# A change to a kernel

A Trainium2 kernel in Tile. Each change is traced through the code before it is run; then its result is given, and at the end why.

## The inputs

From the reference program:

~~~python
D_MODEL = 1024
BATCH = 1
SEQ = 2048
DEPTH = 1
CTX_LEN = 256
GRID_W = 64
CHUNK = 128
ROWS_PER_CHUNK = CHUNK // GRID_W
GM_HEADS = 8
GM_HEAD_DIM = 128
GM_WIDTH = GM_HEADS * GM_HEAD_DIM
SSD_HEADS = 16
SSD_HEAD_DIM = 64
SSD_WIDTH = SSD_HEADS * SSD_HEAD_DIM
SSD_STATE = 128
SSD_GROUPS = 2
SSD_HPG = SSD_HEADS // SSD_GROUPS
SSD_CONV = 5
SSD_CHUNK = 128
CONV_CH = SSD_WIDTH + 2 * SSD_GROUPS * SSD_STATE
SSD_IN_WIDTH = SSD_WIDTH + CONV_CH + 2 * SSD_HEADS
MIX_WIDTH = GM_WIDTH + SSD_WIDTH
IN_WIDTH = 2 * GM_WIDTH + SSD_IN_WIDTH
FFN_HIDDEN = -(-8 * D_MODEL // (3 * 256)) * 256
N_MOD = 6
EPS = 1e-6
kernel_name = "hybrid_gmlp_ssd_dit_block"
_first_inputs = setup_inputs
_narrow_inputs = setup_inputs
~~~

The reference program's inputs, by name, type and shape:

~~~text
x: float32 [1, 2048, 1024]
c: float32 [1, 1024]
ctx: float32 [1, 256, 1024]
c_ctx: float32 [1024]
w_ada: float32 [1, 1024, 6144]
b_ada: float32 [1, 6144]
norm1_w: float32 [1, 1024]
w_in: float32 [1, 1024, 4640]
gm_norm_w: float32 [1, 1024]
gm_ws: float32 [1, 8, 128, 128]
gm_bs: float32 [1, 8, 128]
conv_w: float32 [1, 5, 1536]
conv_b: float32 [1, 1536]
ssd_A_log: float32 [1, 2, 16]
ssd_dt_bias: float32 [1, 2, 16]
ssd_D: float32 [1, 16]
ssd_norm_w: float32 [1, 1024]
w_out: float32 [1, 2048, 1024]
norm2_w: float32 [1, 1024]
ffn_w13: float32 [1, 1024, 5632]
ffn_w2: float32 [1, 2816, 1024]
final_norm_w: float32 [1024]
~~~

## The kernel

This version passes the check below. Parts that the changes do not touch are left out, as marked.

~~~python
from contextlib import ExitStack
import concourse.bass as bass
import concourse.tile as tile
from concourse import bass_utils, mybir
from concourse._compat import with_exitstack
F32 = mybir.dt.float32
F32R = mybir.dt.float32r
I32 = mybir.dt.int32
AF = mybir.ActivationFunctionType
ALU = mybir.AluOpType
PSUM = bass.MemoryType.PSUM
P = 128
D = 1024
KT = D // P
SEQ = 2048
CTX = 256
NCH = SEQ // P
NCC = CTX // P
TB = 512
BLK = 1024
NH = 16
HD = 64
STR_P = (1, 2, 6, 5, 7, 3, 4)
# ... lines 24 to 30 stand in the diff
NREC = 2
# ... lines 32 to 38 stand in the diff
XBC_ORDER = (8, 10, 9, 11, 0, 1, 2, 3, 4, 5, 6, 7)
HID = 2816
NJ = HID // P
EPS = 1e-6
GELU_C = 0.7978845608028654
GELU_A = 0.044715
U_XBC = 0
U_U = U_XBC + 12
U_V = U_U + 8
U_Z = U_V + 8
U_O = U_Z + 8
U_F = U_O + 16
N_UNITS = U_F + 3 * NJ
V_BADA = 0
V_N1 = 48
V_N2 = 56
V_FN = 64
V_SN = 72
V_GN = 80
V_CB = 88
V_CW = 100
V_N = V_CW + 60
C_LE = 0
C_GT = 128
C_GE = 256
C_LT = 384
C_ID = 512
C_N = 640
R_X = 0
R_B = 512
R_C = 640
R_WF = 768
R_WB = 896
R_N = 1024
@with_exitstack
def kernel_body(ctx: ExitStack, tc: tile.TileContext, xT, ctxp, cc, crow, wad1, wad2, vecs, rows,
                             gmb, wall, wdt, gmw, csts, outT, dbg=None):
    nc = tc.nc
    V, S, G, PE, DMA = nc.vector, nc.scalar, nc.gpsimd, nc.tensor, nc.sync
    keep = ctx.enter_context(tc.tile_pool(name="keep", bufs=1))
    pjs = ctx.enter_context(ExitStack())
    wp = pjs.enter_context(tc.tile_pool(name="wp", bufs=NWP, side="right"))
    ws = pjs.enter_context(tc.tile_pool(name="ws", bufs=2, side="right"))
    ap_ = pjs.enter_context(tc.tile_pool(name="act", bufs=16, side="right"))
    psm = ctx.enter_context(tc.tile_pool(name="psm", bufs=4, space=PSUM))
    pss = ctx.enter_context(tc.tile_pool(name="pss", bufs=4, space=PSUM))
    mix = ctx.enter_context(ExitStack())
    xi = mix.enter_context(tc.tile_pool(name="xin", bufs=NX))
    sp = mix.enter_context(tc.tile_pool(name="sml", bufs=8))
    cst = mix.enter_context(tc.tile_pool(name="cst", bufs=1))
    tpa = mix.enter_context(tc.tile_pool(name="tmpa", bufs=NTMA))
    def tma():
        return tpa.tile([P, 520], F32, name="tma", tag="tma")
    tmp = tma
# ... lines 93 to 113 left out
    x2scr = [tc.dram_tile([P, SEQ], F32, name=f"x2scr{i}") for i in range(8)]
    ascr = [[tc.dram_tile([7, P, TB], F32, name=f"ascr{b}_{i}") for i in range(NJ // 2)] for b in range(2)]
    cscr = {(p, k): tc.dram_tile([P, TB], F32, name=f"cscr{p}_{k}") for p in STR_P[2:] for k in range(4)}
# ... lines 117 to 131 left out
    def ada_load(n):
        for _ in range(n):
            w = actt().bitcast(F32).rearrange("p a b -> p (a b)")
            DMA.dma_start(w, wad1[len(ada_w)])
            ada_w.append(w)
    def ada_mm(nb, rs):
# ... lines 138 to 140 left out
        r = tmp()
        V.tensor_scalar(out=r[0:2, :TB], in0=pr[0:2, :], scalar1=0.5, scalar2=None, op0=ALU.mult)
        rs.append(r)
# ... lines 144 to 149 left out
    def ada_rest(mk):
        sb = []
        for i in range(2):
# ... lines 153 to 156 left out
            sb.append(r)
# ... lines 158 to 175 left out
    def unit(u):
        assert order[upos[1]] == u
        upos[1] += 1
        while upos[0] < min(len(order), upos[1] + PRE):
            fifo.append(load_unit(order[upos[0]]))
            upos[0] += 1
        return fifo.pop(0)
# ... lines 183 to 190 left out
    def mm3(ps, terms, late=False):
        n = len(terms)
        if late:
            for i, (lh, ll, rh, rl) in enumerate(terms):
                PE.matmul(ps, lhsT=lh, rhs=rh, start=(i == 0), stop=False)
                PE.matmul(ps, lhsT=ll, rhs=rh, start=False, stop=False)
            for i, (lh, ll, rh, rl) in enumerate(terms):
                PE.matmul(ps, lhsT=lh, rhs=rl, start=False, stop=(i == n - 1))
            return
        for i, (lh, ll, rh, rl) in enumerate(terms):
# ... lines 201 to 203 left out
    def newton(ms, w):
# ... lines 205 to 209 left out
        for _ in range(3):
# ... lines 211 to 222 left out
    def sq_acc(acc, x, mk, eng=V):
        sq = mk()
        S.activation(sq[:, :TB], x, AF.Square)
        if acc is None:
            return sq
        eng.tensor_tensor(out=acc[:, :TB], in0=acc[:, :TB], in1=sq[:, :TB], op=ALU.add)
        return acc
    def rstd_store(acc, dst, mk):
        ps = smp()
        PE.matmul(ps, lhsT=ones, rhs=acc[:, :TB], start=True, stop=True)
        rb = rstd_of(ps, TB, mk)
        DMA.dma_start(dst, rb[0:1, :TB])
    def stats_x(tb, mk):
        acc = None
        for k in range(KT):
            t = mk()
            DMA.dma_start(t[:, :TB], xT[k * P:(k + 1) * P, tb * TB:(tb + 1) * TB])
            acc = sq_acc(acc, t[:, :TB], mk)
            yield
        yield
        rstd_store(acc, rscr[tb], mk)
# ... lines 244 to 248 left out
    def modulate(xt, rb, dst, eng, a, sh):
        xt, rb = xt[:, :TB], rb[:, :TB]
        hi, lo = dst[:, 0, :], dst[:, 1, :]
        if eng is V:
# ... lines 253 to 260 left out
    def load_h1(tb, rb):
        hs = []
        for k in range(KT):
            t = xin()
            DMA.dma_start(t[:, :TB], xT[k * P:(k + 1) * P, tb * TB:(tb + 1) * TB])
            h = actt()
            modulate(t, rb, h, (G, V)[MOD1[k]], a1[:, k, 0:1], m_sb[:, k, 0:1])
            hs.append(h)
        return hs
    def sum_sq(xs, n, eng=V):
        acc = None
        for x in xs:
            sq = tma()
            S.activation(sq[:, :n], x, AF.Square)
            if acc is not None:
                eng.tensor_tensor(out=acc[:, :n], in0=acc[:, :n], in1=sq[:, :n], op=ALU.add)
            else:
                acc = sq
        ps = smp()
        PE.matmul(ps[:, :n], lhsT=ones, rhs=acc[:, :n], start=True, stop=True)
# ... lines 281 to 285 left out
    for k in range(KT):
        t = xin()
        DMA.dma_start(t[:, :TB], xT[k * P:(k + 1) * P, 2 * TB:3 * TB])
        x2s.append(t[:, :TB])
# ... lines 290 to 293 left out
    for i in range(KT // 2):
        t = wp.tile([P, D], F32R, name="wlo", tag="wlo").bitcast(F32)
        DMA.dma_start(t[:, :2 * NX2], ctxp[i])
        xcs.append(t[:, :2 * NX2])
    x3t = [wp.tile([P, D], F32R, name="whi", tag="whi").bitcast(F32) for _ in range(4)]
    x3s = [x3t[k // 2][:, (k % 2) * TB:(k % 2 + 1) * TB] for k in range(KT)]
    def first_units():
        fifo.append(load_unit(order[upos[0]]))
        upos[0] += 1
    def load_x3():
        for k in range(KT):
            DMA.dma_start(x3s[k], xT[k * P:(k + 1) * P, 3 * TB:4 * TB])
# ... lines 306 to 351 left out
    def dt_block(c0, stat):
        nch = sum(n for n, _ in stat) // P
        dfs = []
        for n, xs in stat:
# ... lines 356 to 359 left out
            df = tmp()
            S.copy(df[0:64, :n], pd[0:64, :n])
            dfs.append((df, n))
# ... lines 363 to 381 left out
        f, b = slice(0, 16), slice(16, 32)
# ... lines 383 to 387 left out
        cs = slice(c0, c0 + nch)
# ... lines 389 to 401 left out
    def conv(raw, ch, n):
        acc = tma()
        S.activation(acc[:, :n], raw[:, 0:n], AF.Identity, scale=cw[:, ch, 0:1], bias=cw[:, ch, 5:6])
        for j in range(1, 5):
            V.scalar_tensor_tensor(out=acc[:, :n], in0=raw[:, j:j + n], scalar=cw[:, ch, j:j + 1], in1=acc[:, :n],
                                   op0=ALU.mult, op1=ALU.add)
        th = tma()
        S.activation(th[:, :n], acc[:, :n], AF.Tanh)
        V.scalar_tensor_tensor(out=acc[:, :n], in0=th[:, :n], scalar=1.0, in1=acc[:, :n], op0=ALU.add, op1=ALU.mult)
        return acc
# ... lines 412 to 421 left out
    def xbc(blk, hs, hc, tail):
        tb0 = blk * 2
        bt = {}
        def convs(ch, raws, rc):
            return (conv(rc, ch, 256) if rc is not None else None), [conv(raws[j], ch, TB) for j in range(2)]
        def finish(ch, oc, os):
            if oc is not None:
                to_tok(oc, 256, 4, ch)
                yield
            for j in range(2):
# ... lines 432 to 437 left out
                if ch >= 10:
# ... lines 439 to 442 left out
                    for c in range(4):
                        cs = slice(c * P, (c + 1) * P)
# ... lines 445 to 452 left out
        def mm_ctx(ch, u, raws, rc):
            hi, lo = u
            psc = mmp()
            cs = slice(256, 258) if ch >= 10 else slice(0, 258)
# ... lines 457 to 462 left out
        def mm_x(ch, u, raws, j, late=False):
            hi, lo = u
            ps = mmp()
            mm3(ps, [(hi[:, k * P:(k + 1) * P], lo[:, k * P:(k + 1) * P], hs[j][k][:, 0, :], hs[j][k][:, 1, :]) for k in range(KT)], late)
            S.copy(raws[j][:, 2:514], ps)
            if j == 0:
                G.tensor_copy(raws[1][:, 0:2], raws[0][:, 512:514])
                if blk == 1:
                    G.tensor_copy(halo[:, ch, :], raws[0][:, 2:4])
            else:
                G.tensor_copy(raws[0][:, 514:516], raws[1][:, 2:4])
                if blk == 1:
# ... lines 475 to 477 left out
        def bufs(ch):
            return [xin() for _ in range(2)], (tmp() if hc is not None and ch < 10 else None)
        pre = {}
        if hc is not None:
            for ch in XBC_ORDER[:NSK]:
                pre[ch] = (unit(U_XBC + ch),) + bufs(ch)
# ... lines 484 to 486 left out
        s1 = s2 = s3 = None
        for ch in XBC_ORDER:
            if s1 is not None:
                s3, s2 = s2, (s1[0],) + convs(*s1)
# ... lines 491 to 494 left out
            else:
                u = unit(U_XBC + ch)
                raws, rc = bufs(ch)
                if hc is not None:
                    mm_ctx(ch, u, raws, rc)
                else:
                    G.memset(raws[0][:, 0:2], 0.0)
                for j in range(2):
                    mm_x(ch, u, raws, j)
                    yield
                    if j == 0 and s3 is not None:
                        yield from finish(*s3)
                        s3 = None
            if s3 is not None:
                yield from finish(*s3)
                s3 = None
            s1 = (ch, raws, rc)
        next(tail)
        s1 = (s1[0],) + convs(*s1)
        yield from finish(*s2)
        next(tail, None)
        yield from finish(*s1)
    def gelu2(ps, mk):
        s = mk()
        S.activation(s[:, :TB], ps, AF.Square, scale=GELU_A ** 0.5)
        V.scalar_tensor_tensor(out=s[:, :TB], in0=s[:, :TB], scalar=1.0, in1=ps, op0=ALU.add, op1=ALU.mult)
        S.activation(s[:, :TB], s[:, :TB], AF.Tanh, scale=GELU_C)
        V.scalar_tensor_tensor(out=s[:, :TB], in0=s[:, :TB], scalar=1.0, in1=ps, op0=ALU.add, op1=ALU.mult)
        return s
    def stat_terms(hs, c, us, off):
        j, cc_ = divmod(c, 4)
        cs = slice(cc_ * P, (cc_ + 1) * P)
        r = []
        for k in range(KT):
            hi, lo = us[k // 2]
            fs = slice((k % 2) * TB, (k % 2 + 1) * TB)
            r.append((hs[j][k][:, 0, cs], hs[j][k][:, 1, cs], hi[:, fs], lo[:, fs]))
        return r
    def proj_u(blk, hs):
        for h0 in range(0, 8, 2):
            us = [unit(U_U + h0), unit(U_U + h0 + 1)]
            for j in range(2):
                ts_ = slice((blk * 2 + j) * TB, (blk * 2 + j + 1) * TB)
                for i, (hi, lo) in enumerate(us):
                    m = tmp()
                    DMA.dma_start(m[:, :TB], mscr[h0 + i][:, ts_])
                    ps = mmp()
                    mm3(ps, [(hi[:, k * P:(k + 1) * P], lo[:, k * P:(k + 1) * P], hs[j][k][:, 0, :], hs[j][k][:, 1, :]) for k in range(KT)])
# ... lines 543 to 549 stand in the diff
            for h in range(4):
                hd = hh * 4 + h
                gw = sp.tile([P, 2, P], F32, name="gw", tag="gw", bufs=2)
                DMA.dma_start(gw[:, 0, :], gmw[:, hd * P:(hd + 1) * P])
                DMA.dma_start(gw[:, 1, :], gmb[:, hd * P:(hd + 1) * P].broadcast_to([P, P]))
                ps = smp()
                for c in range(4):
                    PE.matmul(ps[:, c * P:(c + 1) * P], lhsT=vh[c][:, h * P:(h + 1) * P], rhs=gw[:, 0, :], start=True, stop=True)
                m = tmp()
                V.scalar_tensor_tensor(out=m[:, :TB].rearrange("p (c x) -> p c x", x=P), in0=ps.rearrange("p (c x) -> p c x", x=P),
                                       scalar=vec[:, V_GN + hd:V_GN + hd + 1], in1=gw[:, 1:2, :].broadcast_to([P, 4, P]),
                                       op0=ALU.mult, op1=ALU.add)
                DMA.dma_start(mscr[hd][:, ts_], m[:, :TB])
        prev = None
        for hh in range(2):
            us = [unit(U_V + hh * 4 + i) for i in range(4)]
            for j in range(2):
                vh = []
                for c in range(4):
                    ps = mmp()
                    mm3(ps, stat_terms(hs, j * 4 + c, us, 0))
                    v = gelu2(ps, xin)
                    sq = tmp()
                    ms = sml()[:, :4]
                    for h in range(4):
                        S.activation(sq[:, h * P:(h + 1) * P], v[:, h * P:(h + 1) * P], AF.Square, accum_out=ms[:, h:h + 1])
                    V.tensor_scalar(out=ms, in0=ms, scalar1=1.0 / P, scalar2=4 * EPS, op0=ALU.mult, op1=ALU.add)
                    r = newton(ms, 4)
                    V.tensor_tensor(out=v[:, :TB].rearrange("p (a b) -> p a b", b=P), in0=v[:, :TB].rearrange("p (a b) -> p a b", b=P),
                                    in1=bc(r.rearrange("p (a o) -> p a o", o=1), P), op=ALU.mult)
# ... lines 580 to 589 stand in the diff
            for c in range(8):
                ps = mmp()
                mm3(ps, stat_terms(hs, c, us, 0))
                t = tmp()
# ... lines 594 to 600 stand in the diff
        V.tensor_tensor(out=xd[:, :TB].rearrange("p (a b) -> p a b", b=HD),
                        in0=rc[:, R_X:R_X + TB].rearrange("p (a b) -> p a b", b=HD),
                        in1=bc(ddt[:, ci, o:o + 8].rearrange("p (a o) -> p a o", o=1), HD), op=ALU.mult)
        ps = smp()
        PE.matmul(ps, lhsT=rc[:, R_B:R_B + P], rhs=xd[:, :TB], start=True, stop=True)
        return ps
    def state_step(pool, rc, g, ci, d, h):
        ps = state_in(rc, g, ci, d)
        if h is None:
            hn = pool.tile([P, TB], F32, name=f"h{d}{g}", tag=f"h{d}{g}")
            V.tensor_copy(hn, ps)
            return hn
        o = d * 16 + g * 8
        t = tma()
        V.tensor_tensor(out=t[:, :TB].rearrange("p (a b) -> p a b", b=HD), in0=h.rearrange("p (a b) -> p a b", b=HD),
                        in1=bc(tot[:, ci, o:o + 8].rearrange("p (a o) -> p a o", o=1), HD), op=ALU.mult)
        V.tensor_tensor(out=h, in0=t[:, :TB], in1=ps, op=ALU.add)
        return h
    hst = {}
    def load_rec(pool, ci, g, full):
        rc = pool.tile([P, R_N], F32, name="rec_sb", tag="rec_sb")
        w = R_N if full else R_C
        DMA.dma_start(rc[:, :w], rec[ci // 4][g][ci % 4][:, :w])
        return rc
    def ssd_ctx(rp, hp):
        for g in range(2):
            c0, c1 = load_rec(rp, 16, g, False), load_rec(rp, 17, g, False)
            for d, order in ((0, ((16, c0), (17, c1))), (1, ((17, c1), (16, c0)))):
                h = None
                for ci, rc in order:
                    h = state_step(hp, rc, g, ci, d, h)
                hst[(d, g)] = h
                yield
    def ssd_bwd(rp, hp, chunks):
        for c in chunks:
            for g in range(2):
                DMA.dma_start(hscr[c][:, g * TB:(g + 1) * TB], hst[(1, g)])
# ... lines 638 to 644 stand in the diff
        return {"rc": load_rec(rp, c, g, True)}
    def y_seg(st, c, g):
        rc = st["rc"]
        Gt = []
        for q in range(2):
            h0 = g * 8 + q * 4
            fb, bb = tma()[:, :TB], tma()[:, :TB]
            o = ((c % 4) * 32 + h0) * P
            DMA.dma_start(fb, fscr[c // 4][:, o:o + TB].broadcast_to([P, TB]))
            DMA.dma_start(bb, fscr[c // 4][:, o + 16 * P:o + 16 * P + TB].broadcast_to([P, TB]))
            A = tma()[:, :TB]
            for e in range(4):
                es = slice(e * P, (e + 1) * P)
                h = h0 + e
                S.activation(bb[:, es], bb[:, es], AF.Identity, bias=nacs[:, c, h:h + 1])
                V.scalar_tensor_tensor(out=fb[:, es], in0=fb[:, es], scalar=acs[:, c, h:h + 1], in1=bb[:, es], op0=ALU.subtract, op1=ALU.min)
                S.activation(A[:, es], rc[:, R_WF:R_WF + P], AF.Copy, scale=dt_sb[:, c, h:h + 1])
                V.scalar_tensor_tensor(out=A[:, es], in0=rc[:, R_WB:R_WB + P], scalar=dt_sb[:, c, 16 + h:17 + h], in1=A[:, es], op0=ALU.mult, op1=ALU.add)
# ... lines 663 to 669 stand in the diff
            G.tensor_tensor(out=h3(xd), in0=h3(rc[:, R_X:R_X + TB]), in1=hv(ddt[:, c, g * 8:g * 8 + 8]), op=ALU.mult)
            st["xd"] = xd
# ... lines 672 to 678 stand in the diff
        py, pf, pb = smp(), smp(), smp()
        PE.matmul(pf, lhsT=rc[:, R_C:R_C + P], rhs=h, start=True, stop=True)
        PE.matmul(pb, lhsT=rc[:, R_C:R_C + P], rhs=hb, start=True, stop=True)
        for e in range(8):
            PE.matmul(py[:, e * HD:(e + 1) * HD], lhsT=Gt[e // 4][:, (e % 4) * P:(e % 4 + 1) * P],
                      rhs=rc[:, R_X + e * HD:R_X + (e + 1) * HD], start=True, stop=True)
# ... lines 685 to 691 stand in the diff
            G.tensor_tensor(out=h3(h), in0=h3(h), in1=hv(tot[:, c, g * 8:g * 8 + 8]), op=ALU.mult)
            V.tensor_tensor(out=h, in0=h, in1=pS, op=ALU.add)
        V.tensor_tensor(out=ya, in0=ya, in1=yb, op=ALU.add)
# ... lines 695 to 713 stand in the diff
            for i in range(4):
                PE.transpose(out=ps[:, i * P:(i + 1) * P], in_=ys[g][:, i * P:(i + 1) * P], identity=ident)
            t = tma()[:, :TB]
# ... lines 717 to 723 stand in the diff
        st[0] = y_load(rp, *its[0])
        yield from y_seg(st[0], *its[0])
        st[1] = y_load(rp, *its[1])
        ys, ms, norm, store = [], None, None, None
        for i, (c, g) in enumerate(its):
            if i + 1 < len(its):
                yield from y_seg(st[i + 1], *its[i + 1])
            if norm is not None:
                yield from y_norm(*norm[:2])
                norm, store = None, (norm[0], norm[2])
            if g == 0:
                ys, ms = [], sml()[:, :2]
            y = yield from y_out(st.pop(i), c, g, ms)
            ys.append(y)
            if i + 2 < len(its):
                st[i + 2] = y_load(rp, *its[i + 2])
            if store is not None and g == 0:
                yield from y_store(*store)
                store = None
            if g == 1:
                norm = (ys, ms, c)
        yield from y_norm(*norm[:2])
        yield from y_store(norm[0], norm[2])
    def load_mix(tb, half):
        hj = []
        for k in range(KT):
            t = xin()
            if half == 0:
                DMA.dma_start(t[:, :TB], gmscr[k][:, tb * TB:(tb + 1) * TB])
                sn = 0.5
            else:
                DMA.dma_start(t[:, :TB], sscr[tb][k * P:(k + 1) * P, :])
                sn = vec[:, V_SN + k:V_SN + k + 1]
            a = actt()
            S.activation(a[:, 0, :], t[:, :TB], AF.Copy, scale=sn)
            V.scalar_tensor_tensor(out=a[:, 1, :], in0=t[:, :TB], scalar=sn, in1=a[:, 0, :].bitcast(F32), op0=ALU.mult, op1=ALU.subtract)
            hj.append(a)
        return hj
# ... lines 762 to 767 stand in the diff
                ts_ = slice((blk * 2 + j) * TB, (blk * 2 + j + 1) * TB)
                for i, (hi, lo) in enumerate(us):
# ... lines 770 to 801 stand in the diff
        done = set()
        while len(done) < len(live):
            for i, l in enumerate(live):
                if i in done:
                    continue
                l[2] += l[1] if main[0] is not None else 1
                while l[2] >= 1:
                    l[2] -= 1
                    try:
                        next(l[0])
                    except StopIteration:
                        done.add(i)
                        break
    def chain(*gens):
        for g in gens:
            yield from g
    cctx = ExitStack()
    cp = cctx.enter_context(tc.tile_pool(name="ctxp", bufs=1))
    hcp = [cp.tile([P, 2, 2, NX2], F32R, name=f"hc{k}") for k in range(KT // 2)]
    hc = [hcp[k // 2][:, k % 2, :, :] for k in range(KT)]
    hs = [[], []]
    def put(x, dst, n, a, sh):
        S.activation(dst[:, 0, n], x, AF.Identity, scale=a, bias=sh)
        G.tensor_scalar(out=x, in0=x, scalar1=a, scalar2=sh, op0=ALU.mult, op1=ALU.add)
        V.tensor_tensor(out=dst[:, 1, n], in0=x, in1=dst[:, 0, n].bitcast(F32), op=ALU.subtract)
    for k in range(KT):
        h = actt()
        put(x2s[k], h, slice(0, TB), a1[:, k, 0:1], m_sb[:, k, 0:1])
        hs[0].append(h)
    for i, t in enumerate(xcs):
        ks = slice(2 * i, 2 * i + 2)
        t3 = t.rearrange("p (a b) -> p a b", a=2)
        for k in range(2):
            V.scalar_tensor_tensor(out=t3[:, k, 0:CTX], in0=t3[:, k, 0:CTX], scalar=a1[:, 2 * i + k, 1:2], in1=rbc[:, 0:CTX], op0=ALU.mult, op1=ALU.mult)
            V.tensor_scalar(out=t3[:, k, 0:CTX], in0=t3[:, k, 0:CTX], scalar1=m_sb[:, 2 * i + k, 1:2], scalar2=None, op0=ALU.add)
        V.tensor_tensor(out=t3[:, :, CTX:NX2], in0=t3[:, :, CTX:NX2],
                        in1=rbc[:, CTX:NX2].rearrange("p (o b) -> p o b", o=1).broadcast_to([P, 2, 2]), op=ALU.mult)
        V.tensor_tensor(out=t3[:, :, CTX:NX2], in0=t3[:, :, CTX:NX2], in1=bc(a1[:, ks, 0:1], 2), op=ALU.mult)
        V.tensor_tensor(out=t3[:, :, CTX:NX2], in0=t3[:, :, CTX:NX2], in1=bc(m_sb[:, ks, 0:1], 2), op=ALU.add)
        S.copy(hcp[i][:, :, 0, :], t3)
        V.tensor_tensor(out=hcp[i][:, :, 1, :], in0=t3, in1=hcp[i][:, :, 0, :].bitcast(F32), op=ALU.subtract)
    rb3 = sum_sq(x3s, TB, G)
    for k in range(KT):
        h = actt()
        V.tensor_tensor(out=x3s[k], in0=x3s[k], in1=rb3[:, :TB], op=ALU.mult)
        put(x3s[k], h, slice(0, TB), a1[:, k, 0:1], m_sb[:, k, 0:1])
        hs[1].append(h)
    def stat(hs_):
        return [(TB, [(h[:, 0, :], h[:, 1, :]) for h in hj]) for hj in hs_]
    for _ in xbc(1, hs, hc, dt_block(8, stat(hs) + [(CTX, [(h[:, 0, 0:CTX], h[:, 1, 0:CTX]) for h in hc])])):
        pass
    cctx.close()
    rp = mix.enter_context(tc.tile_pool(name="recp", bufs=NREC))
    hp = mix.enter_context(tc.tile_pool(name="hp", bufs=1))
    LEAD = 8
    h0 = []
    run((chain(proj_v(1, hs), proj_u(1, hs), early(proj_z(1, hs), 16, LEAD, lambda: [load_h1(j, load_rb(rscr[j], tmp)) for j in range(2)], h0)), 1),
        (chain(ssd_ctx(rp, hp), ssd_bwd(rp, hp, range(15, 7, -1)), stats_x(0, tma), stats_x(1, tma), ada_rest(tma)), 1.4))
    hs = h0
# ... lines 861 to 877 stand in the diff
        return t2a.tile([P, TB], F32, name="t2", tag="t2")
    def x2t(n):
        return t2() if n >= NT2B else late[0].tile([P, TB], F32, name="x2t", tag="x2t")
    def w4():
        return w4p.tile([P, D], F32, name="w4", tag="w4")
    def hl4():
        return hlw.tile([P, D], F32R, name="hl4", tag="hl4")
    def split(x, hi, lo, eng=V):
        S.copy(hi, x)
        eng.tensor_tensor(out=lo, in0=x, in1=hi.bitcast(F32), op=ALU.subtract)
    def sub(o, a, b, eng):
        eng.tensor_tensor(out=o, in0=a, in1=b, op=ALU.subtract)
    def add(o, a, b, eng):
        eng.tensor_tensor(out=o, in0=a, in1=b, op=ALU.add)
    A0, A1 = slice(0, TB), slice(TB, D)
    hl = {}
    def hl_tiles(ps):
        for p in ps:
            pool = hla if p in STR_P[:2] else hlb
            for k in range(4):
                hl[p, k] = pool.tile([P, 2, TB], F32R, name=f"hl{p}_{k}", tag=f"hl{p}_{k}")
    def prep_hl(blk, ps):
        rb = []
        for j in range(2):
            r = t2()
            DMA.dma_start(r, r2scr[blk * 2 + j].broadcast_to([P, TB]))
            rb.append(r)
        for k in range(4):
            h = {}
            for q in (0, 1):
                for j in range(2):
                    kk = k + 4 * q
                    x = t2()
                    DMA.dma_start(x, x2scr[kk][:, (blk * 2 + j) * TB:(blk * 2 + j + 1) * TB])
                    V.scalar_tensor_tensor(out=x, in0=x, scalar=a2[:, kk:kk + 1], in1=rb[j], op0=ALU.mult, op1=ALU.mult)
                    S.activation(x, x, AF.Identity, bias=m_sb[:, 24 + kk, 0:1])
                    h[q, j] = x
            def put2(p, x):
                if p in ps:
                    t = hl[p, k]
                    split(x, t[:, 0, :], t[:, 1, :])
                else:
                    DMA.dma_start(cscr[p, k], x)
# ... lines 921 to 937 left out
    def hl_back(p):
        xs = []
        for k in range(4):
            x = t2()
            DMA.dma_start(x, cscr[p, k])
            xs.append(x)
# ... lines 944 to 975 left out
    def f1_prep(raw):
        out = {}
        for _ in f1_parts(raw, out):
            pass
        return out
    def f1_mm(ps, w, hl, p, first):
        hi, lo = w[p]
        for k in range(4):
            ms_ = slice(k * P, (k + 1) * P)
# ... lines 985 to 988 left out
    def w2_sums(i):
# ... lines 990 to 992 left out
        s1, s2, s4 = t2(), t2(), t2()
        add(s1, a[:, A1], b[:, A1], G)
        sub(s2, s1, a[:, A0], G)
        sub(s4, b[:, A0], s2, G)
        sub(a[:, A1], a[:, A0], a[:, A1], G)
        for q, s in ((5, s1), (6, s2), (3, s4), (7, a[:, A1])):
            DMA.dma_start(wscr[i][WQ[q]], s)
    def ffn1(blk, raws, first=None):
        ws_ = {0: first or f1_prep(raws.pop(0))}
        st = {}
        act = {}
        def stage_x(t):
            s = st[t] = {"A": mmp(), "B": smp()}
            f1_mm(s["A"], ws_[t], hl, 1, True)
            s["s1"] = t2()
            S.copy(s["s1"], s["A"])
            f1_mm(s["B"], ws_[t], hl, 2, True)
            add(s["s1"], s["B"], s["s1"], V)
        def stage_y(t):
            s = st[t]
            s["C"] = smp()
            f1_mm(s["A"], ws_[t], hl, 6, False)
            s["u2"] = t2()
            S.copy(s["u2"], s["A"])
            f1_mm(s["C"], ws_[t], hl, 5, True)
            s["c22"] = t2()
            S.copy(s["c22"], s["C"])
            f1_mm(s["A"], ws_[t], hl, 7, False)
            add(s["c22"], s["A"], s["c22"], V)
            S.activation(s["c22"], s["c22"], AF.Silu)
        def stage_z(t):
            s = st.pop(t)
            f1_mm(s["C"], ws_[t], hl, 3, False)
            add(s["u2"], s["C"], s["u2"], V)
            V.tensor_tensor(out=s["u2"], in0=s["u2"], in1=s["c22"], op=ALU.mult)
            f1_mm(s["A"], ws_.pop(t), hl, 4, False)
            S.activation(s["c22"], s["A"], AF.Silu)
            V.tensor_tensor(out=s["s1"], in0=s["s1"], in1=s["c22"], op=ALU.mult)
            act[t] = (s["s1"], s["u2"])
            if t % 2:
                (b11, b12), (b21, b22) = act.pop(t - 1), act.pop(t)
                t1, tt = t2(), t2()
                sub(t1, b12, b11, V)
                sub(tt, b22, t1, V)
                sub(b12, b22, b12, V)
                t4 = t2()
                sub(t4, b21, tt, V)
                for q, x in ((1, b11), (2, b21), (6, tt), (5, t1), (7, b12), (3, b22), (4, t4)):
                    DMA.dma_start(ascr[blk][t // 2][AQ[q]], x)
        for t in range(NJ + 1):
            if t + 2 < NJ:
                raws[t + 2] = f1_load(t + 2)
            if t + 1 < NJ:
                ws_[t + 1] = f1_prep(raws.pop(t + 1))
            if t < NJ:
                stage_x(t)
            if t > 0:
# ... lines 1050 to 1057 stand in the diff
        NK = NJ // 2
        steps = [(p, i) for p in STR_P for i in range(NK)]
        raw, rdy = {}, {}
        bank = {}
        x2 = {}
        def load(n):
            p, i = steps[n]
            w = raw[n] = w4()
            DMA.dma_start(w[:, A0], ascr[blk][i][AQ[p]])
            if p in WQ:
                src_ = wscr[i][WQ[p]]
            else:
                hh, c = {1: (2 * i, A0), 2: (2 * i + 1, A0), 4: (2 * i + 1, A1)}[p]
                src_ = wall[U_F + 3 * hh + 2][:, c]
            DMA.dma_start(w[:, A1], src_)
        def prep(n):
            w = raw.pop(n)
            hi, lo = hl4(), hl4()
            split(w, hi, lo)
            rdy[n] = (hi, lo)
        def upd(p, m):
            j, mo = {1: (0, 0), 2: (0, 0), 6: (1, 0), 3: (1, 0), 5: (1, 4), 7: (1, 4), 4: (0, 4)}[p]
            if (j, mo + m) not in x2:
                x = x2[j, mo + m] = x2t(len(x2))
                DMA.dma_start(x, x2scr[mo + m][:, (blk * 2 + j) * TB:(blk * 2 + j + 1) * TB])
            x = x2[j, mo + m]
            V.scalar_tensor_tensor(out=x, in0=bank[p][m], scalar=m_sb[:, 40 + mo + m, 0:1], in1=x, op0=ALU.mult, op1=ALU.add)
        acc = [None, None]
        LD, PP = 4, 2
        for n in range(LD):
            load(n)
        for n in range(PP):
            prep(n)
        for n, (p, i) in enumerate(steps):
            if n + LD < len(steps):
                load(n + LD)
            if n + PP < len(steps):
                prep(n + PP)
            if i == 0:
                bank[p] = bank[1] if p in (6, 7, 4) else bank[5] if p == 3 else [mmp() if p == 1 else smp() for _ in range(4)]
            hi, lo = rdy.pop(n)
            fst, lst, cont = i == 0 and p in (1, 2, 5), i == NK - 1, p not in (1, 2, 5)
            for m in range(4):
                ms_ = slice(TB + m * P, TB + (m + 1) * P)
# ... lines 1102 to 1104 left out
            if i == NK - 1:
                for m in range(4):
                    upd(p, m)
                    j, mm = {2: (0, m), 7: (1, 4 + m), 3: (1, m), 4: (0, 4 + m)}.get(p, (None, None))
                    if j is not None:
                        acc[j] = sq_acc(acc[j], x2[j, mm], t2, (G, V)[j] if p != 4 else V)
                if p == 3:
                    final(blk, 1, x2, acc[1])
                if p == 4:
                    final(blk, 0, x2, acc[0])
            next(side, None)
        for _ in side:
            pass
    def final(blk, j, x2, acc):
        ts_ = slice((blk * 2 + j) * TB, (blk * 2 + j + 1) * TB)
        ps = smp()
        PE.matmul(ps, lhsT=ones, rhs=acc[:, :TB], start=True, stop=True)
        rb = rstd_of(ps, TB, t2)
        for k in range(KT):
            x = x2[j, k]
            V.scalar_tensor_tensor(out=x, in0=x, scalar=vec[:, V_FN + k:V_FN + k + 1], in1=rb[:, :TB], op0=ALU.mult, op1=ALU.mult)
            DMA.dma_start(outT[k * P:(k + 1) * P, ts_], x)
    def slow(g, skip, every):
        for _ in range(skip):
            yield
        for _ in g:
            for _ in range(every):
                yield
    box = []
# ... lines 1134 to 1143 left out
    run((out_half(1, 1, s1, t2, box, acc1), 1), (border(), 1))
    pjs.close()
    hlw = ctx.enter_context(tc.tile_pool(name="hlw", bufs=NHL, reuse_waits="tile", side="right"))
    hlb = ctx.enter_context(tc.tile_pool(name="hlb", bufs=1, reuse_waits="tile", side="right"))
    late.append(ctx.enter_context(tc.tile_pool(name="t2b", bufs=NT2B, reuse_waits="tile", side="right")))
    w0 = {}
    parts = f1_parts(raws.pop(0), w0)
    hl_tiles(STR_P[2:])
    next(parts)
    back[5] = hl_back(5)
    next(parts)
# ... lines 1155 to 1157 left out
    next(parts)
    back[3] = hl_back(3)
    hl_split(7, back[7])
    next(parts, None)
# ... lines 1162 to 1173 left out
def _layout(inputs):
# ... lines 1175 to 1206 left out
    out = {
        "xT": g["x"][0].T,
        "ctxp": np.concatenate([g["ctx"][0].T, g["x"][0].T[:, BLK - 2:BLK]], axis=1).reshape(4, 2, P, CTX + 2).transpose(0, 2, 1, 3).reshape(4, P, 2 * (CTX + 2)),
# ... lines 1210 to 1217 left out
def kernel(**inputs):
    import numpy as _np
    import concourse.bacc as _bacc
    from concourse.bass_utils import run_bass_kernel_spmd as _run
# ... lines 1222 to 1224 left out
    for name, a in lay.items():
        arrays[f"in_{name}_dram"] = a
        args.append(nc.dram_tensor(f"in_{name}_dram", a.shape, mybir.dt.from_np(a.dtype), kind="ExternalInput").ap())
    args.append(nc.dram_tensor("out_0_dram", (D, SEQ), F32, kind="ExternalOutput").ap())
# ... lines 1229 to 1232 left out
~~~

## The check

Each version is built for the chip and then run in the instruction-level simulator with its race detector on. The run must end, and the outputs must be finite and agree with the reference within bounds. A version can fail by a data race, a semaphore race, a deadlock, NaN or inf, wrong values, a read of memory that it has not written, or a refusal by the build. The simulator fills memory that was never written with NaN and refuses most reads of bytes that still belong to an earlier tile. Tile gives a tile its slot at its first write; tiles of one tag take their slots in the order in which the code first writes them, while other ready work may be reordered; a deadlock over slots is found when the kernel is built. The race detector takes semaphore waits and drains, with what follows from them, as order. Queue order serves between TensorE's matmuls and transposes, except in the row-tile case below; on another engine it does not order a compute instruction's write after an earlier compute instruction's read, whatever the distance. It also counts as data races, when nothing orders them, two engines on one PSUM bank and 32-partition quadrant, reads included; two matmuls from different row tiles of one tiling mode into one bank and quadrant; and two Pool instructions in which different Q7 cores both read or both write the same 16 partitions, the cores being counted from each operand's start partition. A wait on an engine's compute instruction covers its earlier compute instructions. Most reads of SBUF or PSUM bytes last written under another tensor's name are refused, padding included.

## Change 1, to the kernel above

~~~diff
--- before.py
+++ after.py
@@ -24,7 +24,7 @@
 AQ = {p: i for i, p in enumerate(STR_P)}
 WQ = {6: 0, 5: 1, 7: 2, 3: 3}
 NT2A = 14
-NT2B = 3
+NT2B = 2
 NW4 = 5
 NHL = 9
 NTMA = 14
@@ -32,7 +32,10 @@
 NX = 8
 PRE = 3
 NWP = 6
-SIDE = 2.74
+SHARE = 1.15
+W_MM = 5.4
+W_Z, W_V, W_U, W_O, W_MIX = 1.4, 5.8, 2.8, 1.45, 11.4
+W_ST, W_SEG, W_Y1, W_Y2, W_Y3, W_NORM, W_TR = (0.85, 2.1), (0, 3.2), (2.9, 1.4), (0.85, 3.0), (0, 0.7), (0, 3.7), (1.0, 0)
 ADA0 = 4
 NSK = 2
 MOD1 = (1, 0, 1, 1, 0, 1, 1, 1)
@@ -543,7 +546,7 @@
                     t = gelu2(ps, tmp)
                     V.tensor_tensor(out=t[:, :TB], in0=t[:, :TB], in1=m[:, :TB], op=ALU.mult)
                     DMA.dma_start(gmscr[h0 + i][:, ts_], t[:, :TB])
-                    yield
+                    yield W_MM, W_U
     def proj_v(blk, hs):
         def mixing(hh, j, vh):
             ts_ = slice((blk * 2 + j) * TB, (blk * 2 + j + 1) * TB)
@@ -580,10 +583,10 @@
                     vh.append(v)
                     if c == 1 and prev is not None:
                         mixing(*prev)
-                    yield
+                    yield W_MM, W_V
                 prev = (hh, j, vh)
         mixing(*prev)
-        yield
+        yield 0, 0
     def proj_z(blk, hs):
         for g in range(2):
             us = [unit(U_Z + g * 4 + i) for i in range(4)]
@@ -594,7 +597,7 @@
                 S.activation(t[:, :TB], ps, AF.Tanh, scale=0.5)
                 V.scalar_tensor_tensor(out=t[:, :TB], in0=t[:, :TB], scalar=1.0, in1=ps, op0=ALU.add, op1=ALU.mult)
                 DMA.dma_start(zscr[blk * 8 + c][:, g * TB:(g + 1) * TB], t[:, :TB])
-                yield
+                yield W_MM, W_Z
     def state_in(rc, g, ci, d):
         xd = tma()
         o = d * 16 + g * 8
@@ -638,7 +641,7 @@
                 if c > 0:
                     rc = load_rec(rp, c, g, False)
                     hst[(1, g)] = state_step(hp, rc, g, c, 1, hst[(1, g)])
-                yield
+                yield W_ST
     h3 = lambda t: t.rearrange("p (a b) -> p a b", b=HD)
     hv = lambda ap: bc(ap.rearrange("p (a o) -> p a o", o=1), HD)
     def y_load(rp, c, g):
@@ -663,7 +666,7 @@
             S.activation(fb, fb, AF.Exp)
             G.tensor_tensor(out=A, in0=A, in1=fb, op=ALU.mult)
             Gt.append(A)
-            yield
+            yield W_SEG
         st["G"] = Gt
         if c < NCH - 1:
             xd = tma()[:, :TB]
@@ -672,7 +675,7 @@
         hb = tma()[:, :TB]
         DMA.dma_start(hb, hscr[c][:, g * TB:(g + 1) * TB])
         st["hb"] = hb
-        yield
+        yield 0, 0
     def y_out(st, c, g, ms):
         rc, Gt, hb = st["rc"], st["G"], st["hb"]
         h = hst[(0, g)]
@@ -685,7 +688,7 @@
         ya, yb = tma()[:, :TB], hb
         V.tensor_tensor(out=h3(ya), in0=h3(pf), in1=hv(eac[:, c, g * 8:g * 8 + 8]), op=ALU.mult)
         V.tensor_tensor(out=h3(yb), in0=h3(pb), in1=hv(eac[:, c, 16 + g * 8:16 + g * 8 + 8]), op=ALU.mult)
-        yield
+        yield W_Y1
         if c < NCH - 1:
             pS = smp()
             PE.matmul(pS, lhsT=rc[:, R_B:R_B + P], rhs=st["xd"], start=True, stop=True)
@@ -695,19 +698,19 @@
         V.tensor_tensor(out=ya, in0=ya, in1=py, op=ALU.add)
         G.tensor_tensor(out=h3(yb), in0=h3(rc[:, R_X:R_X + TB]), in1=hv(row[:, 64 + g * 8:64 + g * 8 + 8]), op=ALU.mult)
         V.tensor_tensor(out=ya, in0=ya, in1=yb, op=ALU.add)
-        yield
+        yield W_Y2
         zt = tma()[:, :TB]
         DMA.dma_start(zt, zscr[c][:, g * TB:(g + 1) * TB])
         V.tensor_tensor(out=ya, in0=ya, in1=zt, op=ALU.mult)
         S.activation(zt, ya, AF.Square, accum_out=ms[:, g:g + 1])
-        yield
+        yield W_Y3
         return ya
     def y_norm(ys, ms):
         V.tensor_scalar(out=ms, in0=ms, scalar1=1.0 / TB, scalar2=4 * EPS, op0=ALU.mult, op1=ALU.add)
         r = newton(ms, 2)
         for g in range(2):
             S.activation(ys[g], ys[g], AF.Copy, scale=r[:, g:g + 1])
-        yield
+        yield W_NORM
     def y_store(ys, c):
         for g in range(2):
             ps = smp()
@@ -717,7 +720,9 @@
             S.copy(t, ps)
             DMA.dma_start(sscr[c // 4][g * TB:(g + 1) * TB, (c % 4) * P:(c % 4 + 1) * P].rearrange("(i p) t -> p i t", p=P),
                           t.rearrange("p (i t) -> p i t", t=P))
-            yield
+            yield W_TR
+        stored[0] = c + 1
+    stored = [0]
     def ssd_y(rp):
         its = [(c, g) for c in range(NCH) for g in range(2)]
         st = {}
@@ -762,6 +767,14 @@
     def out_half(blk, half, hs, tmp=tma, last=None, last_acc=None):
         acc = [None, None]
         pend = None
+        nxt = []
+        def fetch(m, j):
+            t = tmp()
+            ts_ = slice((blk * 2 + j) * TB, (blk * 2 + j + 1) * TB)
+            DMA.dma_start(t[:, :TB], xT[m * P:(m + 1) * P, ts_] if half == 0 else x2scr[m][:, ts_])
+            nxt.append(t)
+        todo = [(m0 + i, j) for m0 in range(0, 8, 2) for j in range(2) for i in range(2)]
+        fetch(*todo.pop(0))
         for m0 in range(0, 8, 2):
             us = [unit(U_O + half * 8 + m0), unit(U_O + half * 8 + m0 + 1)]
             for j in range(2):
@@ -770,32 +783,47 @@
                     m = m0 + i
                     ps = mmp()
                     mm3(ps, [(hi[:, k * P:(k + 1) * P], lo[:, k * P:(k + 1) * P], hs[j][k][:, 0, :], hs[j][k][:, 1, :]) for k in range(KT)])
-                    t = tmp()
-                    DMA.dma_start(t[:, :TB], xT[m * P:(m + 1) * P, ts_] if half == 0 else x2scr[m][:, ts_])
+                    t = nxt.pop(0)
+                    if todo:
+                        fetch(*todo.pop(0))
                     V.scalar_tensor_tensor(out=t[:, :TB], in0=ps, scalar=m_sb[:, 16 + m, 0:1], in1=t[:, :TB], op0=ALU.mult, op1=ALU.add)
                     DMA.dma_start(x2scr[m][:, ts_], t[:, :TB])
                     if pend is not None:
                         rstd_store(*pend)
                         pend = None
                     if half == 1:
-                        acc[j] = sq_acc(acc[j], t[:, :TB], last_acc if last_acc and j == 1 and m == 0 else tmp)
+                        acc[j] = sq_acc(acc[j], t[:, :TB], last_acc if last_acc and m == 0 else tmp)
                         if m == 7:
                             pend = (acc[j], r2scr[blk * 2 + j], tmp)
-                            if j == 1:
-                                if last is None:
-                                    rstd_store(*pend)
-                                else:
-                                    last.append(pend)
+                            if last is not None:
+                                last.append(pend)
                                 pend = None
-                    yield
-    def early(gen, total, lead, fn, box):
-        for i in range(total):
+                            elif j == 1:
+                                rstd_store(*pend)
+                                pend = None
+                    yield W_MM, W_O
+    def early(gen, total, lead, fn, box, need=0):
+        for i, w in enumerate(gen):
             if i == total - lead:
+                yield need
                 box.extend(fn())
-            if next(gen, 0) is StopIteration:
-                break
-            yield
-        yield from gen
+                yield (0, W_MIX)
+            yield w
+    def paced(main, side, share):
+        pe = dve = 0.0
+        for w in main:
+            if isinstance(w, int):
+                while stored[0] < w:
+                    next(side)
+                continue
+            pe, dve = pe + w[0], dve + w[1]
+            while dve < share * pe:
+                w = next(side, None)
+                if w is None:
+                    break
+                pe, dve = pe + w[0], dve + w[1]
+        for _ in side:
+            pass
     def run(*gens):
         live = [[g, r, 0.0] for g, r in gens]
         main = live[0]
@@ -861,17 +889,17 @@
     for _ in xbc(0, hs, None, dt_block(0, stat(hs))):
         pass
     m1, m0, s0, s1, h2 = [], [], [], [], []
-    run((chain(proj_z(0, hs), proj_v(0, hs), early(proj_u(0, hs), 16, 6, lambda: [load_mix(2, 0), load_mix(3, 0)], m1),
-               early(out_half(1, 0, m1), 16, 4, lambda: [load_mix(0, 0), load_mix(1, 0)], m0),
-               early(out_half(0, 0, m0), 16, 4, lambda: [load_mix(0, 1), load_mix(1, 1)], s0),
-               early(out_half(0, 1, s0), 16, 2, lambda: [load_mix(2, 1), load_mix(3, 1)], s1)), 1),
-        (chain(ssd_bwd(rp, hp, range(7, -1, -1)), ssd_y(rp)), SIDE))
+    paced(chain(proj_z(0, hs), proj_v(0, hs), early(proj_u(0, hs), 16, 6, lambda: [load_mix(2, 0), load_mix(3, 0)], m1),
+                early(out_half(1, 0, m1), 16, 4, lambda: [load_mix(0, 0), load_mix(1, 0)], m0),
+                early(out_half(0, 0, m0), 16, 4, lambda: [load_mix(0, 1), load_mix(1, 1)], s0, 8),
+                early(out_half(0, 1, s0), 16, 2, lambda: [load_mix(2, 1), load_mix(3, 1)], s1, 16)),
+          chain(ssd_bwd(rp, hp, range(7, -1, -1)), ssd_y(rp)), SHARE)
     mix.close()
     t2a = ctx.enter_context(tc.tile_pool(name="t2a", bufs=NT2A, reuse_waits="tile"))
     hla = ctx.enter_context(tc.tile_pool(name="hla", bufs=1, reuse_waits="tile"))
     w4p = ctx.enter_context(tc.tile_pool(name="w4p", bufs=NW4, reuse_waits="tile"))
     late = []
-    accp = ctx.enter_context(tc.tile_pool(name="accp", bufs=1, reuse_waits="tile"))
+    accp = ctx.enter_context(tc.tile_pool(name="accp", bufs=2, reuse_waits="tile"))
     def acc1():
         return accp.tile([P, TB], F32, name="acc1", tag="acc1")
     def t2():
@@ -1050,8 +1078,10 @@
                 stage_z(t - 1)
             if t < NJ:
                 stage_y(t)
-            if blk == 0 and t == 0:
-                rstd_store(*box.pop())
+            if box and t == 1:
+                for b in box:
+                    rstd_store(*b)
+                box.clear()
             if blk == 0 and t % 2 == 1:
                 w2_sums(t // 2)
     def ffn2(blk, side):
~~~

### Trace

1. The hunks in order.
- `NT2B` 3→2: one fewer slot in pool `t2b`.
- `SIDE` goes; `SHARE = 1.15` and weight tuples arrive.
- Yields in `proj_u`, `proj_v`, `proj_z`, `ssd_bwd`, `y_seg`, `y_out`, `y_norm` and `y_store` carry (PE, DVE) weights; `stored[0] = c + 1` is set after `y_store`.
- `out_half`: `fetch` prefetches one tile (`tma` or `t2`) from `xT` or `x2scr`; the accumulators of both j go to `last_acc` at m == 0; both `pend` go to `last`.
- `early`: `fn()` runs after step total-lead, preceded by an integer yield `need`.
- `paced` replaces `run` for the block-0 phase, so the program order of main and side instructions changes.
- `accp` bufs 1→2.
- `ffn1` drains `box` at t == 1.

2. `out_half` prefetch. `todo` is built as m0, then j, then i, the same nest as the loop: (0,0),(1,0),(0,1),(1,1),(2,0)… The first trip pops (0,0) and fetches (1,0); trip 15 finds `todo` empty. Does a fetch of `x2scr` run ahead of its writer? For half 1 the same (m, block) columns were written by the half-0 generator, which is earlier in the chain. The fetch concerns a different (m, j) from the store of the current trip. Closed by `nxt.pop(0)` and the nest order.

3. `box`. With `last` given, j=0 and j=1 at m=7 both append, holding two `acc1` tiles; `accp` has 2 slots. `ffn1(0)` drains both at t == 1 and clears, so `r2scr[2]` and `r2scr[3]` are written there. The call sites of `prep_hl(1, …)` are left out, so the distance to the readers is not settled here. `t2` tiles at t == 1: `act[0]` 2, `st[1]` 3, plus the temporaries of `rstd_of`, whose lines are left out.

4. Slots and space. `accp` grows by 2048 bytes per partition and `t2b` shrinks by 2048, so the last phase is unchanged. Between `mix.close()` and `pjs.close()` the left side is 28 + 32 + 20 + 4 = 84 KiB and the right is `act` 64 + `wp` 48 + `ws`, whose shapes are left out. The last phase of the passing version is 82 + 36 + 80 + 6 = 204 KiB beside `keep`; the earlier phase equals it if `ws` is 8 KiB. The full sum cannot be formed.
In `ffn2`, at p = 3, 12 `x2` tiles are live, 10 of them in `t2a`, plus two accumulators and one square: 13 of 14. No failure is shown by printed lines.

5. `need` and `stored`. `load_mix(0,1)` and `load_mix(1,1)` read `sscr[0]` and `sscr[1]`, that is chunks 0 to 7, with need 8; `sscr[2]` and `sscr[3]` have need 16. Could `next(side)` raise StopIteration at need 16? The side totals are PE 165.6 and DVE 460.8. After s steps of `out_half(0,1)` the side is pulled while 701.4 + 1.45s < 1.15(597.6 + 5.4s), true from s = 3. The side is exhausted there and `stored[0]` is 16 before step 14. Closed.

6. Scratch produced by main and consumed by the side: `zscr`. The writer is `DMA.dma_start(zscr[blk * 8 + c][:, g * TB:(g + 1) * TB], t[:, :TB])` in `proj_z(0, hs)`, with g outside and c inside. Steps 1 to 8 write g = 0 for c = 0…7; step 9 writes `zscr[0][:, 512:1024]`. The reader is `DMA.dma_start(zt, zscr[c][:, g * TB:(g + 1) * TB])` in `y_out`, after `yield W_Y2`. Does the new pacing keep the read of (c=0, g=1) behind step 9?

7. Work it by net = DVE − 1.15·PE. The side is pulled while the side's net is below 6.21 − 1.4 = 4.81 per main step. Side increments:
- `W_ST`: 2.1 − 0.9775 = 1.1225, sixteen times (8 chunks × 2 groups) = 17.96.
- `W_SEG` 3.2; `W_Y1` 1.4 − 3.335 = −1.935; `W_Y2` 3.0 − 0.9775 = 2.0225; `W_Y3` 0.7.

Order in `ssd_y`: `y_seg` of item 0, `y_seg` of item 1, `y_out` of item 0, `y_seg` of item 2, `y_out` of item 1, which is (c=0, g=1).
Running net: 17.96; after two `y_seg` 30.76; Y1 28.825; Y2 30.8475; Y3 31.5475; two more `W_SEG` 37.9475; the `0, 0` yield changes nothing; Y1 36.0125; Y2 38.035.

8. The budget after 8 main steps is 8 × 4.81 = 38.48. Every prefix in step 7 is below it. Check in the code's own variables at the Y2 yield of item 1: pe = 43.2 + 13.6 + 7.5 = 64.3, and share·pe = 73.945; dve = 11.2 + 33.6 + 19.2 + 2.8 + 6.0 + 0.7 = 73.5. Since 73.5 < 73.945, `while dve < share * pe` holds and `next(side, None)` is called again. That call records the DMA from `zscr[0][:, 512:1024]`.
Main step 9, the only printed writer of those columns, has not been recorded. The margin 0.445 is far above float rounding.

9. Could Tile's dependency tracking rescue it? It orders accesses by the order in which the code records them; a read recorded first has no writer to wait for, and the later write merely becomes a write after a read. Could an earlier phase have filled the columns? `proj_z(1, hs)` writes indices 8 to 15 only, so index 0 is not touched. The definition of `zscr` is left out, but the index expression shows chunk 0 written only by block 0.

10. Did the old pacing order it? `run` with 2.74 gave the side about 22 calls after 8 main steps, while this read sits in call 31 (16 + 3 + 3 + 3 + 3, then the third call of item 1), reached near main step 11. The new weights moved it before step 9. Item (0, g=0) is safe, since `zscr[0][:, 0:512]` is written by step 1.

11. Ranking. The read of the second half of `zscr[0]` before its writer is fixed by the Python order, so it is certain on every schedule. The slot and space questions in steps 3 and 4 show no failure in printed lines. The forecast is a read of never-written DRAM scratch; had it been let through, its NaN fill would pass through `V.tensor_tensor(out=ya, in0=ya, in1=zt, op=ALU.mult)` to the output.

Verdict before the run: it reads memory that it has not written, or goes out of bounds (chance of passing: 4 in 100).

### Result

The version produced NaN or inf.

~~~text
NonfiniteError: zscr0_117 has 65536 nan elements, 100%
~~~

## Trying a fix

Steps 6 to 8 of the trace found this fault. The name zscr0_117 is the scratch of chunk 0, and 65536 NaN elements are 128 × 512, the half that item (0, 1) reads in y_out one main step before proj_z(0, hs) writes it. The side has to wait for that write.

~~~diff
--- before.py
+++ after.py
@@ -598,4 +598,5 @@
                 V.scalar_tensor_tensor(out=t[:, :TB], in0=t[:, :TB], scalar=1.0, in1=ps, op0=ALU.add, op1=ALU.mult)
                 DMA.dma_start(zscr[blk * 8 + c][:, g * TB:(g + 1) * TB], t[:, :TB])
+                zdone.add((blk * 8 + c, g))
                 yield W_MM, W_Z
     def state_in(rc, g, ci, d):
@@ -700,4 +701,6 @@
         V.tensor_tensor(out=ya, in0=ya, in1=yb, op=ALU.add)
         yield W_Y2
+        while (c, g) not in zdone:
+            yield None
         zt = tma()[:, :TB]
         DMA.dma_start(zt, zscr[c][:, g * TB:(g + 1) * TB])
@@ -724,4 +727,5 @@
         stored[0] = c + 1
     stored = [0]
+    zdone = set()
     def ssd_y(rp):
         its = [(c, g) for c in range(NCH) for g in range(2)]
~~~

A yielded None already ends the inner loop of paced, so item (0, 1) stops after main step 8 and reads after step 9 has recorded its write. Later items clear their writers, and the loop on stored cannot spin, since proj_z is over by then. The stall comes before zt is taken, so no extra tile is held. Weights and accumulated sums stay as they were. What remains is a race or wrong value that the NaN hid, or a left-out line. Chance of passing: 85 in 100.

The patched version passed the check.

The patched version passed, so the fault and its cure are confirmed in the simulator; it was not run on a chip. The wait is exact: each `zt` load waits for the write of its own chunk and half, and only the read of item (0, 1) is held, from main step 8 to step 9. The weights and the rest of the change stay. The set `zdone` covers every chunk and half, so no other `zscr` read needs mending.

## Why change 1 failed

The deciding rule is Tile's, not a fact of the chip: it takes dependencies from the order in which Python records accesses, so a load recorded before its store gets no wait on it. In the original kernel `SIDE = 2.74` protected these lines: side call 31 came in round 12, after step 9. A chip would be harmed too (not run): `ya` would be multiplied by whatever that DRAM held.

The trace in hindsight. The forecast was right. Steps 6 to 8 decided it: the sums 38.48, 38.035, 64.3, 73.945 and 73.5 all recount, and step 9 excludes another printed writer.

False in step 5: "true from s = 3. The side is exhausted there". The comparison uses the full side totals, but the last two side yields are `W_TR`, each of which lowers the net by 1.15. Before them the net is 14.16 + 2.3 − 4.76s, still 2.18 at s = 3, so the side ends at s = 4. That is still well before `need` 16, so the step's conclusion stands.

Steps 3 and 4 rested on left-out lines (`rstd_of`, the `prep_hl` calls, `ws`). The patched version keeps those parts and passes, which settles slots and space for the check. The trace named no second fault.

To carry over. When a change re-paces two generators that share DRAM scratch, sum the pacing weights up to each scratch read and check that the main step writing exactly those columns has already been recorded, including the second column half that the producer writes last.
